# A change to a kernel

A Trainium2 kernel in raw Bass. Each change is traced through the code before it is run; then its result is given, and at the end why.

## The inputs

From the reference program:

~~~python
D_MODEL = 1024
BATCH = 1
SEQ = 256
DEPTH = 2
N_A_LAYERS = DEPTH // 2
N_B_LAYERS = DEPTH - N_A_LAYERS
DN_HEADS = 8
DN_HEAD_DIM = D_MODEL // DN_HEADS
DN_WIDTH = DN_HEADS * DN_HEAD_DIM
CONV_K = 4
DN_CHUNK = 64
DA_HEADS = 8
DA_HEAD_DIM = D_MODEL // (2 * DA_HEADS)
DA_V_DIM = 2 * DA_HEAD_DIM
DA_QK_WIDTH = 2 * DA_HEADS * DA_HEAD_DIM
DA_WIDTH = DA_HEADS * DA_V_DIM
Q_BLOCK = 128
N_GROUPS = 4
EXPERTS_PER_GROUP = 8
N_EXPERTS = N_GROUPS * EXPERTS_PER_GROUP
TOP_K = 2
EXPERT_FF = D_MODEL // 2
MOE_BLOCK = 128
ALPHA = (2 * DEPTH) ** 0.25
BETA_INIT = (8 * DEPTH) ** -0.25
LN_EPS = 1e-5
RMS_EPS = 1e-6
DEPTH_2 = 4
N_MIXERS = 3
ALPHA_2 = (2.0 * DEPTH_2) ** 0.25
BETA = (8.0 * DEPTH_2) ** -0.25
HEAD_NORM_EPS = 1e-6
HGRN_EXPAND = 128
HGRN_HEADS = D_MODEL // HGRN_EXPAND
HGRN_DK = HGRN_EXPAND
HGRN_DV = D_MODEL // HGRN_HEADS
HGRN_CHUNK = 64
MLSTM_HEADS = 8
MLSTM_DV = D_MODEL // MLSTM_HEADS
MLSTM_DQK = MLSTM_DV // 2
MLSTM_CONV = 4
MLSTM_CHUNK = 64
def setup_inputs(seed=0):
    out = dict(first_inputs(seed))
    for name, value in second_inputs(seed + 1).items():
        if name != "x":
            out[name + "_2"] = value
    return out
def setup_inputs(seed=0):
    import zlib
    import numpy as np
    out = dict(_drawn_inputs(seed))
    spreads = {}
    factors = {'a_norm_w': 6.704,
     'b_lambda': 6.588,
     'b_subln_w': 5.939,
     'hgrn_norm_w_2': 8.0,
     'hgrn_lb_logits_2': 5.995,
     'mlstm_norm_w_2': 22.124,
     's5_a_re_2': 64.0,
     's5_a_im_2': 64.0,
     's5_log_dt_2': 64.0,
     's5_b_re_2': 64.0,
     's5_b_im_2': 64.0,
     's5_c_re_2': 64.0,
     's5_c_im_2': 64.0}
    for name, (base, spread) in spreads.items():
        noise = np.random.default_rng([zlib.crc32(name.encode()), seed]).standard_normal(out[name].shape)
        drawn = base * np.exp(spread * noise) if base else spread * noise
        out[name] = __import__('jax').numpy.asarray(drawn.astype(out[name].dtype))
    for name, factor in factors.items():
        out[name] = (out[name] * factor).astype(out[name].dtype)
    return out
~~~

## The kernel

This version passes the check below. Parts that the changes do not touch are left out, as marked.

~~~python
import math
from contextlib import ExitStack
import numpy as np
import concourse.bass as bass
from concourse import mybir
F32 = mybir.dt.float32
F32R = mybir.dt.float32r
BF16 = mybir.dt.bfloat16
I16 = mybir.dt.int16
I32 = mybir.dt.int32
ALU = mybir.AluOpType
ACT = mybir.ActivationFunctionType
AX = mybir.AxisListType
P = 128
T = 256
TT = T // P
D = 1024
KT = D // P
# ... lines 19 to 33 left out
UNIT = KT * COLS
FT = COLS // P
GLU_LN = (5, 7, 9, 11)
# ... lines 37 to 56 left out
    def next(self):
        self.n += 1
        return self.n
def tiles_of(table, n, reader):
    return [(table, i, reader) for i in range(n)]
def build(nc, W, out):
    ctx = ExitStack()
    with ctx:
        jobs = Jobs()
        sems, counts = {}, {}
        def sem(name):
            if name not in sems:
                sems[name] = ctx.enter_context(nc.semaphore(name))
            return sems[name]
# ... lines 71 to 75 left out
        act_step, dve_step, pool_step = sem("act_step"), sem("dve_step"), sem("pool_step")
        act_steps, dve_steps, pool_steps = Count(), Count(), Count()
        act_took, dve_took, psum_ready = sem("act_took"), sem("dve_took"), sem("psum_ready")
# ... lines 79 to 100 left out
        hT, hT_r = (x.rearrange("p (j t) -> p j t", j=KT) for x in (hT_[:, 0, :], hT_r_[:, :]))
# ... lines 102 to 129 left out
        def scr(b, n=UNIT, at=0):
            flat = scratch[:, :, :].rearrange("p b n -> p (b n)")
            return flat[:, b * UNIT + at:b * UNIT + at + n]
        def scr_r(b, n=UNIT, at=0):
            return scratch_r[b][:, at:at + n]
# ... lines 135 to 166 left out
        def add_out(w, n, c0=0):
# ... lines 168 to 171 left out
            split_units(base, n, (2, 8))
# ... lines 173 to 175 left out
        def split_units(base, n, bufs, goes_on=False):
            for i in range(n):
                before = base + i - len(bufs) if goes_on or i >= len(bufs) else None
                split[base + i] = len(split), scr_r(bufs[i % len(bufs)]), before
        def unit_high(act, n):
            k, hi, before = split[n]
            await_unit(act, n)
            if before is not None:
                act.wait_ge(*used[before])
            act.copy(hi, slot(n)).then_inc(sem("unit_high"), 1)
        def unit_low(dve, n):
            k, hi, _ = split[n]
            dve.wait_ge(sem("unit_high"), k + 1)
            dve.tensor_tensor(slot_r(n), slot(n), hi, ALU.subtract).then_inc(sem("unit_split"), 1)
# ... lines 190 to 199 left out
        def project_channels(pe, stage, name, n, base, src):
            for i in range(n):
                pe.wait_ge(*bank_free(stage, name, i))
                bank = bank_of(stage, name, i).rearrange("p (c t) -> p c t", c=2)
                terms = products(pe, base + i, src)
                for c in range(2):
                    for j in range(KT):
                        for m, (w, x) in enumerate(terms):
                            mm = pe.matmul(bank[:, c, :], w[:, j, c * P:(c + 1) * P], x[:, j, :],
                                           start=(j == 0 and m == 0), stop=(j == KT - 1 and m == len(terms) - 1))
                mm.then_inc(psum_ready, 1)
        def project_tokens(pe, stage, name, which, base, src):
            for i in which:
                pe.wait_ge(*bank_free(stage, name, i))
                bank = bank_of(stage, name, i).rearrange("p (t c) -> p t c", t=TT)
                terms = products(pe, base + i, src)
                for t in range(TT):
                    for j in range(KT):
                        for m, (w, x) in enumerate(terms):
                            mm = pe.matmul(bank[:, t, :], x[:, j, t * P:(t + 1) * P], w[:, j, :],
                                           start=(j == 0 and m == 0), stop=(j == KT - 1 and m == len(terms) - 1))
                mm.then_inc(psum_ready, 1)
        def project_out(pe, base, n, src):
            for i in range(n):
                terms = products(pe, base + i, src)
                for t in range(TT):
                    for j in range(KT):
                        for m, (w, x) in enumerate(terms):
                            mm = pe.matmul(acc[:, t, i * COLS:(i + 1) * COLS], x[:, j, t * P:(t + 1) * P], w[:, j, :],
                                           start=(j == 0 and m == 0), stop=(j == KT - 1 and m == len(terms) - 1))
# ... lines 230 to 238 stand in the diff
            for t in range(TT):
                if n == 0 and t == 0:
                    pe.wait_ge(sem("x_landed"), 16)
                    pe.wait_ge(sem("masks_ready"), 1)
                for q in range(2):
                    if n > 0:
                        pe.wait_ge(sem("ln_done"), LN_PARTS * (n - 1) + 2 * t + q + 1)
                    pe.wait_ge(*bank_free(f"turn{n}", "hT", 2 * t + q))
                    bank = bank_of(f"turn{n}", "hT", 2 * t + q)
# ... lines 248 to 251 left out
        def turn_act(act, n):
            for t in range(TT):
                for q in range(2):
                    act.wait_ge(psum_ready, job(f"turn{n}", "hT", 2 * t + q))
                    bank = bank_of(f"turn{n}", "hT", 2 * t + q)
                    act.copy(hT[:, 4 * q:4 * q + 4, t * P:(t + 1) * P],
# ... lines 258 to 278 stand in the diff
        bn_s = small[:, 0:24].rearrange("p (t c s) -> p t c s", t=TT, c=2)
        mean_var = small[:, 24:28].rearrange("p (t s) -> p t s", t=TT)
        ln_sd = small[:, 28:30]
        ln_rstd = small[:, 30:32]
        def ln_params(pool, n, g, b):
            before, count = {0: ("head_normed", HEAD_NORM["dn"]), 2: ("head_normed", HEAD_NORM["da"]),
                             HG_LN[0]: ("head_normed", HEAD_NORM["hg0"]), ML_TURN: ("head_normed", HEAD_NORM["ml"]),
                             S5_TURN: ("s5_gelu", KT), HG_LN[1]: ("head_normed", HEAD_NORM["hg1"])}.get(n, ("ln_done", LN_PARTS * n))
# ... lines 287 to 289 left out
        def ln_dve(dve, n, alpha, wait_mix, mix=acc, by_tile=True):
# ... lines 291 to 306 left out
            for t in range(TT):
# ... lines 308 to 310 left out
                for x in halves:
                    v.scalar_tensor_tensor(out=h[:, t, x], in0=h[:, t, x], scalar=mean_var[:, t, 0:1], in1=ln_gb[:, 0, x],
                                           op0=ALU.subtract, op1=ALU.mult).then_inc(dve_step, 1)
# ... lines 314 to 323 left out
        glu_hi = {"gate": [scr_r(4), scr_r(0)], "up": [scr_r(5), scr_r(1)], "down": [scr_r(2), scr_r(3)]}
        silu_b = [scr(8, 512), scr(8, 512, 512)]
        hid_lo = [scr_r(8, 512), scr_r(8, 512, 512)]
        hid_hi = [scr_r(8, 512, 1024), scr_r(8, 512, 1536)]
# ... lines 328 to 399 left out
        def glu_high(act, g, kind, s, i=0):
# ... lines 401 to 405 left out
            act.copy(glu_hi[kind][s % 2], slot(n)).then_inc(sem(f"glu_{kind}_high"), 1)
        def glu_low(dve, g, kind, s, i=0):
# ... lines 408 to 410 left out
            dve.tensor_tensor(slot_r(n), slot(n), glu_hi[kind][s % 2], ALU.subtract).then_inc(sem(f"glu_{kind}_split"), 1)
# ... lines 412 to 422 left out
        def glu_dve_step(dve, g, s, i=0):
# ... lines 424 to 436 left out
            dve.tensor_tensor(lo, hid, hi, ALU.subtract).then_inc(sem("glu_hid_done"), 1)
# ... lines 438 to 462 left out
        def ffn_src(layer):
            w1, w2 = W["ffn_w_gate_up_2"], W["ffn_w_down_2"]
# ... lines 465 to 591 left out
        def head_norm_dve(dve, key, o, tmp, st, gate, w=None, eps=RMS_EPS, scale=1.0):
# ... lines 593 to 601 left out
            for t, hs in enumerate(halves):
# ... lines 603 to 613 left out
                else:
                    v.tensor_tensor(heads(x), heads(x), w.unsqueeze(1).broadcast_to([P, H, HD]), ALU.mult).then_inc(sem("head_normed"), 1)
# ... lines 616 to 625 left out
        def weigh_gate(pool, gate, w):
            pool.tensor_tensor(gate.rearrange("p (a n) -> p a n", n=HD), gate.rearrange("p (a n) -> p a n", n=HD),
                               w.unsqueeze(1).broadcast_to([P, 2 * H, HD]), ALU.mult).then_inc(sem("gate_weighted"), 1)
# ... lines 629 to 641 left out
        def o_turn_act(act, key):
            base, total = plan[f"{key}_out"]
            unit_high(act, base)
            for i in range(4):
                act.wait_ge(psum_ready, job(key, "oT", i))
                act.copy(oT_part(o_hi, i), bank_of(key, "oT", i).rearrange("p (c t) -> p c t", c=4)).then_inc(sem("o_high"), 1)
            for i in range(1, 4):
                unit_high(act, base + i)
        def o_turn_dve(dve, key):
            base, total = plan[f"{key}_out"]
            for i in range(4):
# ... lines 653 to 656 left out
                dve.tensor_tensor(oT_part(o_lo, i), bank_of(key, "oT", i).rearrange("p (c t) -> p c t", c=4),
                                  oT_part(o_hi, i), ALU.subtract).then_inc(dve_took, 1)
# ... lines 659 to 822 left out
        def dn_act(act):
            a = act
            for i in range(12):
# ... lines 826 to 832 left out
                a.copy(p[:, :, 3:3 + T], bank.rearrange("p (c n) -> p c n", c=2)).then_inc(act_took, 1)
# ... lines 834 to 871 left out
            for i in range(4):
                act.wait_ge(psum_ready, job("dn", "x0", i))
                bank = bank_of("dn", "x0", i)
                a.copy(X[:, 512 * i:512 * (i + 1)], bank).then_inc(act_took, 1)
                act.wait_ge(act_took, act_reads.next())
            for n in range(1, len(LEVELS)):
                for g in range(4):
# ... lines 879 to 882 left out
                    a.copy(T1[:, 512 * g:512 * (g + 1)], bank).then_inc(act_took, 1)
# ... lines 884 to 893 left out
            for name, dst in (("u0", u0), ("S", S_dn), ("u1", u1)):
                for i in range(2):
                    act.wait_ge(psum_ready, job("dn", name, i))
                    bank = bank_of("dn", name, i)
                    a.copy(dst[:, 512 * i:512 * (i + 1)], bank).then_inc(act_took, 1)
# ... lines 899 to 916 left out
        def dn_dve(dve):
# ... lines 918 to 976 left out
            v.tensor_tensor(kd, g_sum, gc[:, 0, :], ALU.subtract).then_inc(sem("dn_kd"), 1)
# ... lines 978 to 997 left out
            v.tensor_tensor(D16, D16, causal[:, :].unsqueeze(1).broadcast_to([P, 16, P]), ALU.mult).then_inc(dve_step, 1)
            dve.wait_ge(dve_step, dve_steps.next())
            B16 = m16(DB)
            v.tensor_tensor(B16, D16, strict[:, :].unsqueeze(1).broadcast_to([P, 16, P]), ALU.mult).then_inc(dve_step, 1)
# ... lines 1002 to 1008 left out
            for i in range(4):
# ... lines 1010 to 1023 left out
                v.tensor_tensor(x4, idb, x4, ALU.subtract).then_inc(sem("dn_xt"), 1)
                dve.wait_ge(sem("dn_xt"), done("dn_xt"))
            for n in range(1, len(LEVELS)):
# ... lines 1027 to 1032 left out
                for g in range(4):
                    x = slice(512 * g, 512 * (g + 1))
                    if n < len(LEVELS) - 1:
                        dve.wait_ge(psum_ready, job("dn", "u", 4 * n + g))
                        bank = bank_of("dn", "u", 4 * n + g)
                        v.tensor_tensor(X[:, x], X[:, x], bank, ALU.subtract).then_inc(dve_took, 1)
# ... lines 1039 to 1041 left out
                    v.tensor_tensor(XT[:, x], XT[:, x], bank, ALU.subtract).then_inc(dve_took, 1)
# ... lines 1043 to 1121 left out
        def route_dve(dve, l):
# ... lines 1123 to 1140 left out
            v.tensor_tensor(r_ge, grp, over(r_gmax, N_GROUPS), ALU.subtract).then_inc(sem("route_shift"), 1)
# ... lines 1142 to 1166 left out
            v.tensor_tensor(r_ex, r_m2, r_m1, ALU.subtract).then_inc(sem("route_shift"), 1)
# ... lines 1168 to 1252 left out
        def expert_src(layer, kind, half, e):
            w1, w2 = W["moe_w13"], W["moe_w2"]
# ... lines 1255 to 1381 left out
        def put_act(act, s, n):
            act.wait_ge(sem(f"{s}_turned"), n * 2 + 2)
            act.copy(put, psum[:, 0, 0:T]).then_inc(sem(f"{s}_put"), 1)
        def y0_act(act, s, n):
            act.wait_ge(sem(f"{s}_down_products"), n * 2 + 2)
            act.copy(moe_y[:, 0:512], psum[:, 2, :]).then_inc(sem(f"{s}_y0"), 1)
# ... lines 1388 to 1432 left out
        def spill_plan_dve(dve, l):
# ... lines 1434 to 1441 left out
            v.tensor_tensor(spill_cmp, count_up[:, 0:SPILL_BLOCKS].unsqueeze(2).broadcast_to([P, SPILL_BLOCKS, N_EXP]),
                            spill_end.unsqueeze(1).broadcast_to([P, SPILL_BLOCKS, N_EXP]), ALU.is_gt).then_inc(dve_step, 1)
# ... lines 1444 to 1450 left out
            v.tensor_tensor(n_spill, spill_end, n_spill, ALU.subtract).then_inc(dve_step, 1)
# ... lines 1452 to 1454 left out
            v.tensor_tensor(place, rank, n_spill.unsqueeze(1).broadcast_to([P, TT, N_EXP]), ALU.add).then_inc(dve_step, 1)
# ... lines 1456 to 1458 left out
            for k, chosen in enumerate((r_e1, r_e2)):
                v.tensor_tensor(r_cum[:, :, 0:N_EXP], chosen, place, ALU.mult).then_inc(dve_step, 1)
                dve.wait_ge(dve_step, dve_steps.next())
                v.tensor_reduce(place_k[:, k, :].unsqueeze(2), r_cum[:, :, 0:N_EXP], AX.X, ALU.add).then_inc(dve_step, 1)
                dve.wait_ge(dve_step, dve_steps.next())
            v.tensor_copy(gate_k[:, 0, :].unsqueeze(2), r_f).then_inc(dve_step, 1)
            dve.wait_ge(dve_step, dve_steps.next())
            v.tensor_tensor(gate_k[:, 1, :].unsqueeze(2), r_f, r_ex, ALU.mult).then_inc(dve_step, 1)
            dve.wait_ge(dve_step, dve_steps.next())
        def spill_pick_dve(dve, s, i):
            v = dve
            shape = [P, 2, TT, P]
            v.tensor_tensor(match, count_up.unsqueeze(1).unsqueeze(1).broadcast_to(shape),
                            place_k.unsqueeze(3).broadcast_to(shape), ALU.is_equal).then_inc(sem(f"{s}_matched"), 1)
# ... lines 1473 to 1475 left out
            v.tensor_tensor(match, match, gate_k.unsqueeze(3).broadcast_to(shape), ALU.mult).then_inc(sem(f"{s}_matched"), 1)
# ... lines 1477 to 1582 left out
        def da_act(act):
# ... lines 1584 to 1590 left out
            for n, (name, dst) in enumerate((("q", da_q), ("k", da_k))):
                for i in range(4):
                    act.wait_ge(psum_ready, job("da", name, i))
                    bank = bank_of("da", name, i)
                    a.copy(dst[:, 512 * i:512 * (i + 1)], bank).then_inc(act_took, 1)
# ... lines 1596 to 1605 left out
            def turned(hd):
                act.wait_ge(psum_ready, job("da", "aT", hd))
                bank = bank_of("da", "aT", hd)
                a.copy(da_aT[hd % 2], bank[:, 0:DA_S]).then_inc(act_took, 1)
# ... lines 1610 to 1628 left out
        def da_dve(dve):
# ... lines 1630 to 1642 left out
            v.tensor_tensor(da_lam[:, 4:5], da_lam[:, 3:4], da_lam[:, 2:3], ALU.subtract).then_inc(dve_step, 1)
# ... lines 1644 to 1646 left out
            for i in range(3, 11):
                unit_low(dve, plan["da_in"] + i)
# ... lines 1649 to 1660 left out
            def mix(hd):
# ... lines 1662 to 1670 left out
                for n, x in enumerate((slice(0, P), slice(P, DA_S))):
# ... lines 1672 to 1686 left out
            for hd in range(H):
                masked(2 * hd)
                masked(2 * hd + 1)
                if hd == 1:
                    unit_low(dve, plan["da_in"] + 11)
# ... lines 1692 to 1694 left out
                    out_of(hd - 2)
            mix(H - 1)
            out_of(H - 2)
# ... lines 1698 to 1704 stand in the diff
        hg_A10, hg_o, hg_tmp = scr(2, D), scr(5), scr(6)
        hg_lb, hg_om = (small[:, 80 + 16 * n:96 + 16 * n].rearrange("p (o h) -> p o h", o=2) for n in range(2))
        hg_e = small[:, 320:352].rearrange("p (l h) -> p l h", l=4)
# ... lines 1708 to 1710 left out
        def declare_hg(o):
# ... lines 1712 to 1717 left out
            t += tiles_of("o", 4, "dve")
            jobs.declare(f"hg{o}", t + declare_head_norm(), EIGHT)
# ... lines 1720 to 1734 stand in the diff
                for c in range(4):
                    m = 4 * g + c
# ... lines 1737 to 1776 left out
                        mm = e.matmul(dst, A16[:, 2 * hd + 1, :], v8[:, 1, hd, :], start=False, stop=True)
                mm.then_inc(psum_ready, 1)
# ... lines 1779 to 1784 stand in the diff
                act.wait_ge(sem("hg_lb_exp"), done("hg_lb_exp"))
            for i in range(4):
# ... lines 1787 to 1790 left out
                act.wait_ge(act_step, act_steps.next())
                a.activation(hg_k[:, x], bank, ACT.Sigmoid, scale=-1.0).then_inc(act_step, 1)
# ... lines 1793 to 1803 stand in the diff
            def projected(name, i):
                dst, f = {"g": (hg_g, ACT.Silu), "v": (hg_v, ACT.Copy)}[name]
# ... lines 1806 to 1819 left out
            for i in range(2):
                act.wait_ge(psum_ready, job(key, "x10", i))
                bank = bank_of(key, "x10", i)
                a.copy(hg_A10[:, 512 * i:512 * (i + 1)], bank).then_inc(act_took, 1)
# ... lines 1824 to 1826 left out
        def hg_pool(pool, o):
            g = pool
            for n in range(N_LV + 1):
                pool.wait_ge(sem("hg_exp"), (N_LV + 1) * o + n + 1)
                if n == 0:
                    pool.wait_ge(*taken(f"hg{o}", "q", 3))
# ... lines 1833 to 1835 left out
                pool.wait_ge(sem("hg_wq"), done("hg_wq"))
            pool.wait_ge(*taken(f"hg{o}", "g", 3))
# ... lines 1838 to 1843 stand in the diff
                dve.wait_ge(dve_step, dve_steps.next())
                v.tensor_tensor(hg_e, lb_log, hg_m.unsqueeze(1).broadcast_to([P, 4, H]), ALU.subtract).then_inc(sem("hg_lb_shift"), 1)
# ... lines 1846 to 1851 left out
                v.tensor_tensor(hg_e, hg_e, hg_s.unsqueeze(1).broadcast_to([P, 4, H]), ALU.mult).then_inc(dve_step, 1)
# ... lines 1853 to 1856 left out
                dve.wait_ge(dve_step, dve_steps.next())
                v.tensor_tensor(hg_lb[:, 1, :], hg_lb[:, 1, :], hg_e[:, 3, :], ALU.add).then_inc(dve_step, 1)
# ... lines 1859 to 1864 stand in the diff
                v.tensor_scalar(hg_lf[:, x], hg_lf[:, x], hg_om[:, o, hd:hd + 1], hg_lb[:, o, hd:hd + 1],
                                       ALU.mult, ALU.add).then_inc(dve_step, 1)
                dve.wait_ge(dve_step, dve_steps.next())
            v.tensor_scalar(hg_mask, hg_lf, HG_TINY, None, ALU.is_lt).then_inc(dve_step, 1)
# ... lines 1869 to 1874 stand in the diff
                if hd < H - 1:
                    last.then_inc(dve_step, 1)
# ... lines 1877 to 1882 stand in the diff
            v.memset(hg_mask, 1.0).then_inc(dve_step, 1)
            dve.wait_ge(dve_step, dve_steps.next())
# ... lines 1885 to 1888 left out
            def exponents(n):
# ... lines 1890 to 1892 left out
                W = hg_W[n % 2]
                if n < N_LV:
                    nb = UNIT // (2 * m)
                    w, b = (x.rearrange("p (b f r) -> p b f r", f=2, r=m) for x in (W, hg_b))
                    ref = b[:, :, 0, m - 1:m].broadcast_to([P, nb, m])
                    if m < 64:
                        v.tensor_tensor(w[:, :, 1, :], b[:, :, 1, :], ref, ALU.subtract).then_inc(dve_step, 1)
# ... lines 1900 to 1903 left out
                    v.tensor_tensor(w[:, :, 0, :], ref, b[:, :, 0, :], ALU.subtract).then_inc(sem("hg_shift"), 1)
# ... lines 1905 to 1907 left out
                end = lambda c: b[:, :, c, 63:64].broadcast_to([P, H, 64])
# ... lines 1909 to 1912 left out
                v.tensor_tensor(w[:, :, 1, :], end(1), b[:, :, 1, :], ALU.subtract).then_inc(dve_step, 1)
                dve.wait_ge(dve_step, dve_steps.next())
                v.tensor_tensor(w[:, :, 0, :], end(0), b[:, :, 0, :], ALU.subtract).then_inc(dve_step, 1)
# ... lines 1916 to 1918 left out
            def k_part(n):
                m = 1 << n
                dve.wait_ge(sem("hg_exp"), (N_LV + 1) * o + n + 1)
                w, k = (x.rearrange("p (b f r) -> p b f r", f=2, r=m)[:, :, 0, :] for x in (hg_W[n % 2], hg_k))
# ... lines 1923 to 1926 left out
            for g in range(4):
                dve.wait_ge(psum_ready, job(key, "d", g))
                bank = bank_of(key, "d", g)
                v.tensor_tensor(A16[:, 4 * g:4 * g + 4, :], bank.rearrange("p (c n) -> p c n", c=4),
                                          ident[:, :].unsqueeze(1).broadcast_to([P, 4, P]), ALU.mult).then_inc(dve_took, 1)
                dve.wait_ge(dve_took, dve_reads.next())
            for n in range(N_LV):
                exponents(n + 1)
                k_part(n)
                pick = level[:, n, :].bitcast(I16).unsqueeze(1).broadcast_to([P, 4, P])
# ... lines 1937 to 1967 left out
        def ml_pe(pe, base):
            e = pe
            wait_turned(pe, ML_TURN)
# ... lines 1971 to 2026 left out
        def ml_act(act):
            a = act
            base = plan["ml_in"]
            a.copy(ml_gate_r[0], ml_gate_w[:, :, :]).then_inc(sem("ml_gate_high"), 1)
# ... lines 2031 to 2081 left out
        def ml_pool(pool):
            g = pool
            pool.wait_ge(sem("ln_done"), LN_PARTS * ML_TURN)
# ... lines 2085 to 2092 left out
            g.tensor_tensor(g3, g3, ml_w.unsqueeze(1).broadcast_to([P, TT, D]), ALU.mult).then_inc(sem("ml_gate"), 1)
            pool.wait_ge(sem("ml_gate"), done("ml_gate"))
        def ml_dve(dve):
# ... lines 2096 to 2105 left out
            v.tensor_tensor(ml_gate_r[1], ml_gate_w[:, :, :], ml_gate_r[0], ALU.subtract).then_inc(sem("ml_gate_low"), 1)
# ... lines 2107 to 2120 left out
            v.tensor_tensor(r_f, r_f, r_x, ALU.subtract).then_inc(dve_step, 1)
            dve.wait_ge(dve_step, dve_steps.next())
            v.tensor_tensor_scan(r_b, ones[0:H, 0:1].broadcast_to([H, T]), r_f, 0.0, ALU.mult, ALU.add).then_inc(dve_step, 1)
            dve.wait_ge(dve_step, dve_steps.next())
            v.tensor_tensor(r_i, r_i, r_b, ALU.subtract).then_inc(dve_step, 1)
# ... lines 2126 to 2152 left out
            for i in range(4):
                dve.wait_ge(psum_ready, job("ml", "M", i))
                bank = bank_of("ml", "M", i)
                for c in range(2):
                    hd = 2 * i + c
                    v.tensor_scalar(ml_D[:, hd, 0:T], bank[:, c * T:(c + 1) * T], ml_aT[:, 0, hd:hd + 1], 0.0,
                                           ALU.subtract, ALU.max).then_inc(dve_step, 1)
                    dve.wait_ge(dve_step, dve_steps.next())
                    last = v.tensor_scalar(ml_D[:, hd, T:ML_S], bank[:, c * T + P:(c + 1) * T], ml_aT[:, 1, hd:hd + 1],
                                           0.0, ALU.subtract, ALU.max)
# ... lines 2163 to 2167 left out
            for i in range(10, 12):
                unit_low(dve, base + i)
            dve.wait_ge(sem("ml_D_exp"), 1)
            diag = ml_D.rearrange("p h (a n) -> p h a n", a=3)
            for n in (0, 2):
                v.tensor_tensor(diag[:, :, n, :], diag[:, :, n, :],
                                       causal[:, :].unsqueeze(1).broadcast_to([P, H, P]), ALU.mult).then_inc(dve_step, 1)
# ... lines 2175 to 2200 left out
        QT = 4
# ... lines 2202 to 2204 left out
        s5_u, s5_BT, s5_CT, s5_y = scr(0), m16(scr(1)), m16(scr(2)), scr(3)
# ... lines 2206 to 2208 left out
        s5_cst = scr(5).rearrange("p (r q n) -> p r q n", r=2, n=P)
        s5_t = scr(7, 2 * S5_TILES * S5_C).rearrange("p (r j c) -> p r j c", r=2, c=S5_C)
# ... lines 2211 to 2217 stand in the diff
        s5 = {k: small[:, 288 + 32 * i:320 + 32 * i] for i, k in enumerate(names)}
        s5_parity = small[:, 700:702]
        s5_pow = sb("s5_pow", [P, 2, 8, S5_TILES])
        s5_ldt = small[:, 704:704 + S5_G]
        s5_pt = [scr(9, 1024).rearrange("p (r a t) -> p r a t", r=2, a=QT),
                 hT[:, 0:4, :].rearrange("p (r a) (b t) -> p r (a b) t", r=2, b=2)]
# ... lines 2224 to 2226 left out
        s5_base = [scr(9, 1024, 1024).rearrange("p (r a t) -> p r a t", r=2, a=S5_TILES),
                   hT[:, 4:8, :].rearrange("p (r a) (b t) -> p r (a b) t", r=2, t=S5_BASE)]
        def declare_s5():
            t = tiles_of("u", 4, "act") + tiles_of("bT", 4, "act") + tiles_of("cT", 4, "act")
            for q in range(KT):
                t += [("bu", QT * q + j, "dve") for j in range(QT)]
# ... lines 2233 to 2236 left out
        def s5_pe(pe, base):
            e = pe
            wait_turned(pe, S5_TURN)
            project_channels(pe, "s5", "u", 4, base, hT_parts(S5_TURN))
# ... lines 2241 to 2253 left out
            pe.wait_ge(*taken("s5", "cT", 3))
            def y_of(q):
# ... lines 2256 to 2267 stand in the diff
                    pe.wait_ge(*bank_free("s5", "bu", QT * q + j))
                    bank = bank_of("s5", "bu", QT * q + j)
                    rows_ = slice(32 * j, 32 * j + 32)
                    for r in range(2):
                        mm = e.matmul(bank[:, r * T:(r + 1) * T], s5_BT[rows_, r * KT + q, :], u8[rows_, q, :],
# ... lines 2273 to 2278 left out
        def s5_act(act):
            a = act
            for i in range(2):
                unit_high(act, plan["s5_in"] + i)
# ... lines 2283 to 2292 left out
            for i in range(4):
                act.wait_ge(psum_ready, job("s5", "u", i))
                bank = bank_of("s5", "u", i)
                a.copy(s5_u[:, 512 * i:512 * (i + 1)], bank).then_inc(act_took, 1)
                act.wait_ge(act_took, act_reads.next())
                if i < 2:
                    unit_high(act, plan["s5_in"] + 2 + i)
            for name, dst in (("bT", s5_BT), ("cT", s5_CT)):
                for i in range(4):
                    act.wait_ge(psum_ready, job("s5", name, i))
                    bank = bank_of("s5", name, i)
                    a.copy(dst[:, 4 * i:4 * i + 4, :], bank.rearrange("p (c n) -> p c n", c=4)).then_inc(act_took, 1)
                    act.wait_ge(act_took, act_reads.next())
            for q in range(KT):
# ... lines 2307 to 2310 left out
                a.copy(s5_oT[0][:, q, :], x).then_inc(sem("s5_high"), 1)
            base = plan["s5_out"][0]
            for i in range(6):
                unit_high(act, base + i)
            for i in range(4):
                if i < 2:
                    unit_high(act, base + 6 + i)
# ... lines 2318 to 2324 left out
        def s5_pool(pool):
            g = pool
            pool.wait_ge(sem("ln_done"), LN_PARTS * (S5_TURN - 1))
            g.dma_start(s5_ldt[:, :], W["s5_log_dt_2"][0].partition_broadcast(P)).then_inc(sem("s5_landed"), 16)
            for r, (b, c) in enumerate((("s5_b_re_2", "s5_c_re_2"), ("s5_b_im_2", "s5_c_im_2"))):
# ... lines 2330 to 2334 left out
            def double(tab, x, k, tiles):
# ... lines 2336 to 2348 left out
                g.tensor_tensor(c1, c1, x0, ALU.subtract).then_inc(pool_step, 1)
# ... lines 2350 to 2358 left out
            for q in range(KT):
# ... lines 2360 to 2363 left out
                if q >= 2:
                    pool.wait_ge(sem("s5_x"), q - 1)
                tab, tiles = s5_tab[q % 2], slice(QT * q, QT * (q + 1))
                for r in range(2):
                    g.tensor_copy(tab[:, r, :, 0:S5_BASE], s5_base[min(q, 1)][:, r, tiles, :]).then_inc(pool_step, 1)
# ... lines 2369 to 2376 left out
        def s5_dve(dve):
# ... lines 2378 to 2398 left out
            v.tensor_scalar(n_, n_, MAGIC, None, ALU.subtract).then_inc(dve_step, 1)
# ... lines 2400 to 2417 left out
            for k in range(7):
# ... lines 2419 to 2424 left out
                v.tensor_tensor(c2, c2, n_, ALU.subtract).then_inc(dve_step, 1)
# ... lines 2426 to 2434 left out
            for i in range(2, 4):
                unit_low(dve, plan["s5_in"] + i)
# ... lines 2437 to 2451 left out
            for dst, x, y, op in ((cr, nr, ni, ALU.add), (ci, ni, nr, ALU.subtract)):
# ... lines 2453 to 2462 left out
            for b in range(2):
                ps = slice(64 * b, 64 * b + 64)
                sh = [64, S5_TILES, S5_C]
                for r, (x, y, op) in enumerate(((cr, ci, ALU.subtract), (ci, cr, ALU.add))):
# ... lines 2467 to 2492 left out
            def low_of(q):
                x = slice(T * q, T * (q + 1))
# ... lines 2495 to 2501 stand in the diff
                for j in range(QT):
                    dve.wait_ge(psum_ready, job("s5", "bu", QT * q + j))
                    bank = bank_of("s5", "bu", QT * q + j)
                    re, im = (bank[:, r * T:(r + 1) * T].unsqueeze(1).broadcast_to([P, 2, T]) for r in range(2))
                    v.tensor_tensor(w[:, :, j, :], re, tab[:, :, j, :], ALU.mult).then_inc(dve_step, 1)
                    dve.wait_ge(dve_step, dve_steps.next())
                    v.tensor_tensor(g[:, :, j, :], im, tab[:, :, j, :], ALU.mult).then_inc(dve_took, 1)
# ... lines 2509 to 2511 left out
                v.tensor_tensor(w[:, 1, :, :], g[:, 0, :, :], w[:, 1, :, :], ALU.subtract).then_inc(dve_step, 1)
                dve.wait_ge(dve_step, dve_steps.next())
                for j in range(QT):
                    mag = s5["mag"][:, QT * q + j:QT * q + j + 1].broadcast_to([P, T])
# ... lines 2516 to 2530 stand in the diff
                if q >= 2:
                    low_of(q - 2)
# ... lines 2533 to 2535 left out
            for i in range(8):
                unit_low(dve, plan["s5_out"][0] + i)
        def s5_mix_dve(dve, t, c):
            x = slice(512 * c, 512 * (c + 1))
            dve.wait_ge(sem(OUT_UNIT), plan["s5_out"][1])
# ... lines 2541 to 2544 left out
        plan = {}
        def plan_out(stage, w, n=4):
            plan[stage] = add_out(w, n)
# ... lines 2548 to 2550 left out
        plan["dn_in"] = add_projection("dn", "qkv", first_w, 0, 12)
# ... lines 2552 to 2559 left out
        plan["da_in"] = add_projection("da", "q", W["b_w_q"][0], 0, 4)
        add_projection("da", "k", W["kv_w"], 0, 4)
        add_projection("da", "v", W["kv_w"], D, 4)
        split_units(plan["da_in"], 12, (4, 8, 9))
# ... lines 2564 to 2568 left out
        def plan_hg(o):
            declare_turn(HG_LN[o])
            declare_hg(o)
# ... lines 2572 to 2577 stand in the diff
        def plan_ffn(n, turn):
            declare_turn(turn)
            ffn[n] = Glu(FF // COLS, ffn_src(n))
        plan_hg(0)
        plan_ffn(0, 5)
        declare_turn(ML_TURN)
        declare_ml()
        w = W["mlstm_w_in_2"][0]
        plan["ml_in"] = add_projection("ml", "qk", w, 0, 4)
        add_projection("ml", "og", w, 2 * D, 4)
        add_projection("ml", "v", w, D, 4)
        split_units(plan["ml_in"], 12, (8, 9))
        plan_out("ml_out", W["mlstm_w_out_2"][0])
        plan_ffn(1, 7)
        declare_turn(S5_TURN)
        declare_s5()
        plan["s5_in"] = add_projection("s5", "u", W["s5_w_in_2"][0], 0, 4)
        split_units(plan["s5_in"], 4, (1, 2))
        plan_out("s5_out", W["s5_w_out_2"][0])
        plan["s5_zb"] = add_projection("s5", "zb", W["s5_w_out_2"][0], D, 4)
        split_units(plan["s5_zb"], 4, (2, 8), goes_on=True)
# ... lines 2599 to 2601 left out
        def wait_out(stage):
            return lambda dve, t, c: dve.wait_ge(sem(OUT_UNIT), plan[stage][1] - 2 + 2 * c)
# ... lines 2604 to 2613 left out
        def _(pool):
# ... lines 2615 to 2618 left out
            for n, (g, b) in enumerate(norms):
                if n == HG_LN[0]:
                    hg_pool(pool, 0)
                if n == ML_TURN:
                    ml_pool(pool)
                if n == S5_TURN:
                    s5_pool(pool)
                if n == HG_LN[1]:
# ... lines 2627 to 2631 left out
        def _(pe):
            def out_of(key):
                for i in range(4):
                    pe.wait_ge(*taken(key, "oT", i))
                project_out(pe, plan[f"{key}_out"][0], 4, (o_hi, o_lo))
# ... lines 2637 to 2662 left out
            turn_pe(pe, S5_TURN)
            s5_pe(pe, plan["s5_in"])
            pe.wait_ge(sem("s5_split"), KT)
            project_out(pe, plan["s5_out"][0], 4, s5_oT)
            project_tokens(pe, "s5", "zb", range(4), plan["s5_zb"], s5_oT)
            turn_pe(pe, 9)
            swiglu(9, ffn[2])
            turn_pe(pe, HG_LN[1])
            hg_pe(pe, 1, plan["hg1_in"])
# ... lines 2672 to 2675 left out
        def _(act):
            def norm(n):
                ln_act(act, n)
                if n + 1 < N_LN:
                    (turn_parts_act if n + 1 in TURN_LO else turn_act)(act, n + 1)
# ... lines 2681 to 2711 left out
        def _(dve):
# ... lines 2713 to 2717 left out
            turn_parts_dve(dve, 2)
            da_dve(dve)
            ln_dve(dve, 2, ALPHA_FIRST, wait_out("da_out"), by_tile=False)
            route_dve(dve, 1)
            experts_dve(dve, moe[1])
            ln_dve(dve, 3, ALPHA_FIRST, wait_experts(moe[1]))
            hg_dve(dve, 0)
            glu_ahead_dve(dve, ffn[0])
            ln_dve(dve, 4, ALPHA_SECOND, wait_out("hg0_out"), by_tile=False)
            turn_parts_dve(dve, 5)
            glu_dve(dve, ffn[0])
            ln_dve(dve, 5, ALPHA_SECOND, wait_glu(ffn[0]))
            turn_parts_dve(dve, ML_TURN)
# ... lines 2731 to 2733 left out
            turn_parts_dve(dve, 7)
            glu_dve(dve, ffn[1])
            ln_dve(dve, 7, ALPHA_SECOND, wait_glu(ffn[1]))
            turn_parts_dve(dve, S5_TURN)
            s5_dve(dve)
            glu_ahead_dve(dve, ffn[2])
            ln_dve(dve, 8, ALPHA_SECOND, s5_mix_dve, s5_mix, by_tile=False)
            turn_parts_dve(dve, 9)
            glu_dve(dve, ffn[2])
            ln_dve(dve, 9, ALPHA_SECOND, wait_glu(ffn[2]))
            hg_dve(dve, 1)
            glu_ahead_dve(dve, ffn[3])
            ln_dve(dve, 10, ALPHA_SECOND, wait_out("hg1_out"), by_tile=False)
            turn_parts_dve(dve, 11)
            glu_dve(dve, ffn[3])
# ... lines 2749 to 2762 left out
~~~

## The check

Each version is built for the chip and then run in the instruction-level simulator with its race detector on. The run must end, and the outputs must be finite and agree with the reference within bounds. A version can fail by a data race, a semaphore race, a deadlock, NaN or inf, wrong values, a read of memory that it has not written, or a refusal by the build. The simulator fills memory that was never written with NaN and refuses most reads of bytes that still belong to an earlier tile. The race detector takes semaphore waits and drains, with what follows from them, as order. Queue order serves between TensorE's matmuls and transposes, except in the row-tile case below; on another engine it does not order a compute instruction's write after an earlier compute instruction's read, whatever the distance. It also counts as data races, when nothing orders them, two engines on one PSUM bank and 32-partition quadrant, reads included; two matmuls from different row tiles of one tiling mode into one bank and quadrant; and two Pool instructions in which different Q7 cores both read or both write the same 16 partitions, the cores being counted from each operand's start partition. A wait on an engine's compute instruction covers its earlier compute instructions. Most reads of SBUF or PSUM bytes last written under another tensor's name are refused, padding included.

## Change 1, to the kernel above

~~~diff
--- before.py
+++ after.py
@@ -230,9 +230,11 @@
                 mm.then_inc(sem(OUT_UNIT), 1)
         N_LN, LN_PARTS = 12, 2 * TT
         ML_TURN, S5_TURN = 6, 8
-        TURN_LO = {2: 7, ML_TURN: 6, S5_TURN: 8, **{n: 7 for n in GLU_LN}}
+        HG_LN = (4, 10)
+        TURN_LO = {2: 7, ML_TURN: 6, S5_TURN: 8, **{n: 7 for n in GLU_LN + HG_LN}}
         def hT_parts(n):
-            return hT_r, scr_r(TURN_LO[n]).rearrange("p (j t) -> p j t", j=KT)
+            high, low = (scr_r(b).rearrange("p (j t) -> p j t", j=KT) for b in (6, TURN_LO[n]))
+            return (high if n in HG_LN else hT_r), low
         def declare_turn(n):
             jobs.declare(f"turn{n}", tiles_of("hT", 4, "dve" if n in TURN_LO else "act"), FOUR)
         def turn_pe(pe, n):
@@ -258,21 +260,22 @@
                                          bank.rearrange("p (c t) -> p c t", c=4)).then_inc(act_took, 1)
                     act.wait_ge(act_took, act_reads.next())
         def turn_parts_act(act, n):
+            hT_hi = hT_parts(n)[0]
             for i in range(4):
                 t, q = i // 2, i % 2
                 act.wait_ge(psum_ready, job(f"turn{n}", "hT", i))
-                act.copy(hT_r[:, 4 * q:4 * q + 4, t * P:(t + 1) * P],
+                act.copy(hT_hi[:, 4 * q:4 * q + 4, t * P:(t + 1) * P],
                          bank_of(f"turn{n}", "hT", i).rearrange("p (c t) -> p c t", c=4)).then_inc(sem("turn_high"), 1)
                 act.wait_ge(sem("turn_high"), done("turn_high"))
         def turn_parts_dve(dve, n):
-            hT_lo = hT_parts(n)[1]
+            hT_hi, hT_lo = hT_parts(n)
             for i in range(4):
                 t, q = i // 2, i % 2
                 dve.wait_ge(sem("turn_high"), done("turn_high_read"))
                 dve.wait_ge(psum_ready, job(f"turn{n}", "hT", i))
                 dve.tensor_tensor(hT_lo[:, 4 * q:4 * q + 4, t * P:(t + 1) * P],
                                   bank_of(f"turn{n}", "hT", i).rearrange("p (c t) -> p c t", c=4),
-                                  hT_r[:, 4 * q:4 * q + 4, t * P:(t + 1) * P], ALU.subtract).then_inc(dve_took, 1)
+                                  hT_hi[:, 4 * q:4 * q + 4, t * P:(t + 1) * P], ALU.subtract).then_inc(dve_took, 1)
                 dve.wait_ge(dve_took, dve_reads.next())
         def wait_turned(pe, n):
             pe.wait_ge(*taken(f"turn{n}", "hT", 3))
@@ -1698,7 +1701,6 @@
             out_of(H - 1)
             head_norm_dve(dve, "da", da_o, da_tmp, st_h, None, da_norm_w[:, :], scale=1.0 - LAM_INIT)
             o_turn_dve(dve, "da")
-        HG_LN = (4, 10)
         HG_TINY = 2.0 ** -60
         hg_q, hg_k, hg_lf, hg_v, hg_g, hg_b = (scr(n) for n in range(6))
         hg_W, hg_AT, hg_mask = [scr(6), scr(8)], scr(7), scr(9)
@@ -1720,15 +1722,15 @@
         def hg_pe(pe, o, base):
             e, key = pe, f"hg{o}"
             wait_turned(pe, HG_LN[o])
-            project_channels(pe, key, "f", 4, base, hT)
-            project_channels(pe, key, "q", 4, base + 4, hT)
+            project_channels(pe, key, "f", 4, base, hT_parts(HG_LN[o]))
+            project_channels(pe, key, "q", 4, base + 4, hT_parts(HG_LN[o]))
             def project(name, i):
                 project_tokens(pe, key, name, (i,), base + {"g": 8, "v": 12}[name], hT)
+            pe.wait_ge(sem("hg_k"), o + 1)
             for unit in HG_AHEAD:
                 project(*unit)
             q16, k16, A16 = m16(hg_q), m16(hg_k), m16(hg_AT)
             pe.wait_ge(*taken(key, "q", 3))
-            pe.wait_ge(sem("hg_k"), o + 1)
             for g in range(4):
                 pe.wait_ge(*bank_free(key, "d", g))
                 bank = bank_of(key, "d", g)
@@ -1779,6 +1781,9 @@
             o_turn_pe(pe, key, hg_o)
         def hg_act(act, o):
             a, key = act, f"hg{o}"
+            base = plan[f"hg{o}_in"]
+            for i in range(2):
+                unit_high(act, base + i)
             if o == 0:
                 act.wait_ge(sem("hg_lb_shift"), 1)
                 a.activation(hg_e, hg_e, ACT.Exp).then_inc(sem("hg_lb_exp"), 1)
@@ -1793,11 +1798,14 @@
                 act.wait_ge(act_step, act_steps.next())
                 a.copy(hg_b[:, x], bank).then_inc(act_took, 1)
                 act.wait_ge(act_took, act_reads.next())
+                unit_high(act, base + i + 2)
             for i in range(4):
                 act.wait_ge(psum_ready, job(key, "q", i))
                 bank = bank_of(key, "q", i)
                 a.activation(hg_q[:, 512 * i:512 * (i + 1)], bank, ACT.Silu).then_inc(act_took, 1)
                 act.wait_ge(act_took, act_reads.next())
+                if i < 2:
+                    unit_high(act, base + i + 6)
             act.wait_ge(sem("hg_arg"), o + 1)
             a.activation(hg_lf, hg_lf, ACT.Ln).then_inc(sem("hg_log"), 1)
             act.wait_ge(sem("hg_log"), done("hg_log"))
@@ -1838,6 +1846,9 @@
             weigh_gate(pool, hg_g, hg_norm_w[:, o, :])
         def hg_dve(dve, o):
             v, key = dve, f"hg{o}"
+            base = plan[f"hg{o}_in"]
+            for i in range(2):
+                unit_low(dve, base + i)
             if o == 0:
                 lt = lb_log.rearrange("p l h -> p h l")
                 v.tensor_reduce(hg_m, lt, AX.X, ALU.max).then_inc(dve_step, 1)
@@ -1859,6 +1870,10 @@
                 dve.wait_ge(dve_step, dve_steps.next())
                 v.tensor_scalar(hg_om, hg_lb, -1.0, 1.0, ALU.mult, ALU.add).then_inc(dve_step, 1)
                 dve.wait_ge(dve_step, dve_steps.next())
+            v.tensor_tensor(hT[:, :, :], *hT_parts(HG_LN[o]), ALU.add).then_inc(dve_step, 1)
+            dve.wait_ge(dve_step, dve_steps.next())
+            for i in range(2, 6):
+                unit_low(dve, base + i)
             dve.wait_ge(*taken(key, "f", 3))
             for hd in range(H):
                 x = slice(T * hd, T * (hd + 1))
@@ -1869,6 +1884,7 @@
             dve.wait_ge(dve_step, dve_steps.next())
             v.tensor_scalar(hg_lf, hg_lf, HG_TINY, None, ALU.max).then_inc(sem("hg_arg"), 1)
             dve.wait_ge(sem("hg_arg"), done("hg_arg"))
+            unit_low(dve, base + 6)
             for hd in range(H):
                 x = slice(T * hd, T * (hd + 1))
                 last = v.tensor_scalar(hg_k[:, x], hg_k[:, x], hg_om[:, o, hd:hd + 1], None, ALU.mult)
@@ -1877,6 +1893,7 @@
                     dve.wait_ge(dve_step, dve_steps.next())
             last.then_inc(sem("hg_k"), 1)
             dve.wait_ge(sem("hg_k"), done("hg_k"))
+            unit_low(dve, base + 7)
             dve.wait_ge(sem("hg_log"), o + 1)
             v.copy_predicated(hg_lf, hg_mask.bitcast(I32), hg_b).then_inc(dve_step, 1)
             dve.wait_ge(dve_step, dve_steps.next())
@@ -2211,7 +2228,7 @@
         def quad(x):
             return x.rearrange("p (r a t) -> p r a t", r=2, a=QT)
         s5_tab = [quad(scr(4)), quad(scr(5))]
-        s5_w, s5_g, s5_x = quad(scr(6)), quad(scr(7)), [quad(scr(8)), quad(scr(9))]
+        s5_w, s5_g = [quad(scr(6)), quad(scr(8))], [quad(scr(7)), quad(scr(9))]
         s5_oT = [x.rearrange("p (j t) -> p j t", j=KT) for x in (scr_r(0), scr_r(3))]
         s5_sg, s5_mix = (scr(n).rearrange("p (t d) -> p t d", t=TT) for n in (1, 6))
         names = ("dt", "mag", "th", "n", "r", "sin", "half", "den", "cr", "ci", "tmp", "nr")
@@ -2256,12 +2273,13 @@
                 pe.wait_ge(sem("s5_x"), q + 1)
                 pe.wait_ge(*bank_free("s5", "y", q))
                 bank = bank_of("s5", "y", q)
-                x = s5_x[q % 2]
+                w, g = s5_w[q % 2], s5_g[q % 2]
                 for j in range(QT):
                     rows_ = slice(32 * j, 32 * j + 32)
-                    for r in range(2):
-                        mm = e.matmul(bank[rows_, 0:T], s5_CT[:, r * KT + q, rows_], x[:, r, j, :],
-                                      start=(r == 0), stop=(r == 1))
+                    terms = ((0, w[:, 0, j, :]), (0, g[:, 1, j, :]), (1, w[:, 1, j, :]), (1, g[:, 0, j, :]))
+                    for n, (r, x) in enumerate(terms):
+                        mm = e.matmul(bank[rows_, 0:T], s5_CT[:, r * KT + q, rows_], x,
+                                      start=(n == 0), stop=(n == len(terms) - 1))
                 mm.then_inc(psum_ready, 1)
             for q in range(KT):
                 for j in range(QT):
@@ -2495,7 +2513,7 @@
                 dve.wait_ge(sem("s5_high"), q + 1)
                 v.tensor_tensor(s5_oT[1][:, q, :], s5_y[:, x], s5_oT[0][:, q, :], ALU.subtract).then_inc(sem("s5_split"), 1)
             for q in range(KT):
-                tab, w, g, x = s5_tab[q % 2], s5_w, s5_g, s5_x[q % 2]
+                tab, w, g = s5_tab[q % 2], s5_w[q % 2], s5_g[q % 2]
                 dve.wait_ge(sem("s5_table"), q + 1)
                 if q >= 2:
                     dve.wait_ge(psum_ready, job("s5", "y", q - 2))
@@ -2516,15 +2534,13 @@
                     for r in range(2):
                         v.tensor_tensor_scan(g[:, r, j, :], mag, w[:, r, j, :], 0.0, ALU.mult, ALU.add).then_inc(dve_step, 1)
                         dve.wait_ge(dve_step, dve_steps.next())
-                tab2, w2, g2, x2 = (y.rearrange("p r a t -> p r (a t)") for y in (tab, w, g, x))
-                g_re, g_im = (g2[:, r, :].unsqueeze(1).broadcast_to([P, 2, QT * T]) for r in range(2))
-                v.tensor_tensor(x2, g_re, tab2, ALU.mult).then_inc(dve_step, 1)
-                dve.wait_ge(dve_step, dve_steps.next())
-                v.tensor_tensor(w2, g_im, tab2, ALU.mult).then_inc(dve_step, 1)
-                dve.wait_ge(dve_step, dve_steps.next())
-                v.tensor_tensor(x2[:, 0, :], x2[:, 0, :], w2[:, 1, :], ALU.subtract).then_inc(dve_step, 1)
-                dve.wait_ge(dve_step, dve_steps.next())
-                v.tensor_tensor(x2[:, 1, :], x2[:, 1, :], w2[:, 0, :], ALU.add).then_inc(sem("s5_x"), 1)
+                tab2, w2, g2 = (y.rearrange("p r a t -> p r (a t)") for y in (tab, w, g))
+                v.tensor_tensor(w2, g2[:, 0, :].unsqueeze(1).broadcast_to([P, 2, QT * T]), tab2, ALU.mult).then_inc(dve_step, 1)
+                dve.wait_ge(dve_step, dve_steps.next())
+                v.tensor_tensor(g2[:, 0, :], g2[:, 1, :], tab2[:, 0, :], ALU.mult).then_inc(dve_step, 1)
+                dve.wait_ge(dve_step, dve_steps.next())
+                v.scalar_tensor_tensor(out=g2[:, 1, :], in0=g2[:, 1, :], scalar=-1.0, in1=tab2[:, 1, :],
+                                       op0=ALU.mult, op1=ALU.mult).then_inc(sem("s5_x"), 1)
                 dve.wait_ge(sem("s5_x"), done("s5_x"))
                 if q >= 1:
                     y_of(q - 1)
@@ -2572,6 +2588,7 @@
             w = W["hgrn_w_in_2"][o]
             plan[f"hg{o}_in"] = add_projection(f"hg{o}", "f", w, D, 4)
             add_projection(f"hg{o}", "q", w, 0, 4)
+            split_units(plan[f"hg{o}_in"], 8, (8, 3))
             add_projection(f"hg{o}", "g", w, 3 * D, 4)
             add_projection(f"hg{o}", "v", w, 2 * D, 4)
             plan_out(f"hg{o}_out", W["hgrn_w_out_2"][o])
~~~

### Trace

1. Hunks in order.
 - Turn tables: `HG_LN` moves up. `TURN_LO` gains 4 and 10 (low block 7). `hT_parts` gives block 6 as the high part for those turns. `declare_turn` therefore declares turn4 and turn10 with reader "dve".
 - `turn_parts_act` and `turn_parts_dve`: high part from `hT_parts(n)[0]`; semaphores `turn_high`, `dve_took`.
 - The old `HG_LN` line is removed.
 - `hg_pe`: f and q use the split parts; the `hg_k` wait moves before the `HG_AHEAD` units.
 - `hg_act`: `unit_high` for eight units.
 - `hg_dve`: `unit_low` for eight units, and one add that writes `hT` from blocks 6 and 7.
 - S5 buffers: `s5_x` is removed, `s5_w` and `s5_g` are doubled over blocks 6 to 9.
 - `s5_pe`: four matmul terms in place of two. `s5_dve`: products left unsummed.
 - `plan_hg`: `split_units(..., 8, (8, 3))`.

2. Block 6 and 7 lifetime. Do later writers of scr(6) (`hg_W[0]`) and scr(7) (`hg_AT`) overwrite parts that PE still reads? The f and q projections are the PE readers. ACT issues `Ln` after its q loop, which waits `psum_ready` for q 3; DVE waits `hg_log` before `copy_predicated` and the exponents. That orders `hg_W[0]` after the last q matmul. `A16` is written after `psum_ready` of "d", later still. Closed.

3. Split buffers 8 and 3. Unit base+2 reuses block 8 with `before` = base, base+3 reuses block 3 with `before` = base+1, and so on; `unit_high` waits `used[before]`. `hg_v` is scr(3), written once v products exist, which PE issues after q. `hg_W[1]` is scr(8), again behind `hg_log`. Closed.

4. ACT and DVE unit order. ACT: highs 0 and 1, then after f i the high of unit i+2 (2 to 5), after q 0 and q 1 those of 6 and 7. DVE: lows 0, 1, then 2 to 5, then 6 before `hg_k` is scaled, and 7 after `hg_k` is incremented. PE now waits `hg_k` only after the q projections, and q 3 needs low 7, which DVE reaches without PE passing that wait. No cycle arises here provided that f 0 is ever produced.

5. Who reads turn4 out of PSUM? `declare_turn(4)` now names "dve", and `norm(3)` chooses `turn_parts_act(act, 4)`, because 4 is in `TURN_LO`. That function increments only `turn_high`, not `act_took`. `wait_turned(pe, 4)` is `pe.wait_ge(*taken("turn4", "hT", 3))`, which for reader "dve" is a `dve_took` value that counts the four turn tiles. Those increments come only from `turn_parts_dve(dve, 4)`.

6. Is `turn_parts_dve(dve, 4)` called? The DVE body, printed contiguously, reads `ln_dve(dve, 3, ALPHA_FIRST, wait_experts(moe[1]))` and then `hg_dve(dve, 0)`. Other split turns have an explicit call, such as `turn_parts_dve(dve, 5)` after `ln_dve(dve, 4, ...)`. The diff has no hunk in this body. The new head of `hg_dve` is `base = plan[...]` followed by two `unit_low` calls. For turn 10, `ln_dve(dve, 9, ...)` is likewise followed by `hg_dve(dve, 1)`. Could an unprinted, unchanged line call it? In the earlier version `hT_parts(4)` would index `TURN_LO[4]`, a missing key, so an unconditional call could not have existed there. The call is absent.

7. Follow the machine with o = 0.
 - PE runs `turn_pe` for turn 4: four transposed tiles, four `psum_ready` increments.
 - ACT copies four high parts into scr_r(6), then enters `hg_act`, makes highs for base and base+1, does the `Exp` once `hg_lb_shift` is up, and then waits `psum_ready` for f 0.
 - PE enters `hg_pe` and stops at `wait_turned`: `dve_took` is four short of the declared count.
 - DVE does lows 0 and 1, the lower-bound arithmetic and the add into `hT`, then `unit_low(base + 2)`, which waits for a high that ACT issues only after f 0 is taken.
 PE waits for DVE, DVE waits for ACT, ACT waits for PE. No other printed DVE instruction lies ahead of DVE's wait that increments `dve_took`. The cycle holds on every schedule.

8. Does the DVE add race with ACT's writes of block 6? It carries no `turn_high` wait, but DVE's earlier `unit_low(base)` waits `unit_high`, incremented by a later ACT instruction than the four copies, and a wait on that instruction covers the earlier ones. Ordered. The add also reads scr_r(7), the low part, which nobody wrote for turn 4. The bytes there come from earlier phases, the latest certain `scratch_r` write being turn 2's low part; whether `scratch` wrote them afterwards is in lines left out. A refused read at this add is therefore possible, but not shown.

9. S5 algebra. `w2[r]` = g_re·tab_r, `g2[0]` = g_im·tab_0, `g2[1]` = −g_im·tab_1. PE adds w0 + g1 for the real part and w1 + g0 for the imaginary part, which equals the removed sums. `g2[0]` is overwritten only after the first product has been waited on. Buffers of q are reused at q+2, after `psum_ready` of y q. As the Trainium skill says of PSUM, the first matmul of a group must clear the written bits; `start=(n == 0)` opens each four-term chain, and each chain finishes before the next j opens on other row and column quadrants. Closed.

10. `hT` for g and v: DVE's add precedes the `hg_k` increment, and PE's moved `hg_k` wait covers it. Closed, but not reached.

11. Weighing. The missing DVE half of turns 4 and 10 leaves `dve_took` four short, so the stall at hg0's `wait_turned` is certain. The unwritten low block could be refused just before that, depending on unprinted lines. The forecast is a deadlock at the first HGRN layer.

Verdict before the run: it deadlocks (chance of passing: 3 in 100).

### Result

The version read memory that it had not written, or went out of bounds.

~~~text
RuntimeError: Attempt to read data for sbuf tensor scratch_r7 (id: 29) accessed memory that's potentially conflicting with
  - scratch (line 96, 
~~~

## Trying a fix

Steps 6 and 8 found it: with `turn_parts_dve` uncalled for turns 4 and 10, `hg_dve`'s add reads `scratch_r7` (id 29), last written as `scratch` (line 96, where the message is cut). One call heading `hg_dve` mends both layers and supplies step 5's `dve_took`.

~~~diff
--- before.py
+++ after.py
@@ -1847,4 +1847,5 @@
         def hg_dve(dve, o):
             v, key = dve, f"hg{o}"
+            turn_parts_dve(dve, HG_LN[o])
             base = plan[f"hg{o}_in"]
             for i in range(2):
~~~

The call writes all of `scr_r(7)` before the add, and its four `dve_took` increments release `wait_turned`. It comes before every other DVE take of its layer, as `declare_turn` precedes `declare_hg`, so the counts agree. ACT makes the high parts before the unit highs, so no cycle appears. Left-out lines, the unit slots and the S5 buffers, which the run had not yet reached, could still hide a fault, but the printed orders hold. Chance of passing: 84 in 100.

The patched version passed the check.

The pass confirms that both HGRN layers now run to the end, so nothing later in change 1, the S5 buffers included, was at fault; the patched version was not run on a chip. The refused read is turn 4's. Turn 10 was never reached, and before its add turn 9 writes `scr_r(7)` under that block's own name, so "last written as `scratch`" is shown for turn 4 alone. The patch cures the fault, adds no order beyond what the split turn needs and gives up nothing. A call before each `hg_dve` in the DVE body, where the other split turns have theirs, would give the same program order.

## Why change 1 failed

By the check, most reads of bytes last written under another tensor's name are refused, as this add's was. Before the change `turn_act` copied turns 4 and 10 whole into `hT`, and the f and q projections read `hT`, so no low part was needed.

A chip has no such refusal. It would sum a wrong low half, then stall as in step 7. The Trainium skill's page on debugging hangs lists unsatisfiable semaphore waits as a usual cause (not run).

The trace in hindsight. Steps 5 and 6 found the missing call. The forecast failed in step 11. Step 8 left the read of `scr_r(7)` as "possible, but not shown", which holds by the printed lines, and step 11 called the stall certain although it allowed a refusal "just before that". A refusal ends the run first, as step 7's own order shows: DVE does "the add into `hT`" and then stops in `unit_low(base + 2)`. That add needs nothing from PE after the turn 4 transposes, so the read is reached before the cycle can close, and the stall was certain only if that read went through. The printed lines showed a read with no producer in its turn; whether `scratch` had written the block last, which decides the refusal, stood in lines left out.



Step 9 is also loose: "other row and column quadrants" is wrong. `s5_CT[:, r * KT + q, rows_]` contracts over all 128 partitions, so only the column tile changes with j.

To carry over. When a change adds entries to a table that selects a split path, check that every engine's half of that path is called for the new entries. If a half is missing, ask whether some engine can reach a read of its output before the engines stop on a wait for its semaphore.
